# A change to a kernel

A Trainium2 kernel in raw Bass. Each change is traced through the code before it is run; then its result is given, and at the end why.

## The inputs

From the reference program:

~~~python
D_MODEL = 2048
BATCH = 1
SEQ = 256
DEPTH = 2
HEAD_DIM = 128
ATTN_WIDTH = D_MODEL // 2
N_Q_HEADS = ATTN_WIDTH // HEAD_DIM
N_KV_HEADS = max(1, N_Q_HEADS // 4)
GQA_GROUP = N_Q_HEADS // N_KV_HEADS
KV_WIDTH = N_KV_HEADS * HEAD_DIM
WINDOW = 128
BLOCK = 128
GMLP_WIDTH = D_MODEL - ATTN_WIDTH
GMLP_HEAD_DIM = 128
N_GMLP_HEADS = GMLP_WIDTH // GMLP_HEAD_DIM
CHUNK = 128
IN_WIDTH = ATTN_WIDTH + 2 * KV_WIDTH + 2 * GMLP_WIDTH
D_FF = 5632
CONV_WIDTH = 3
ROPE_THETA = 10000.0
EPS = 1e-6
MASK_VALUE = -1e30
DEPTH_2 = 1
CTX_LEN = 256
GRID_W = 64
N_MOD = 6
D_MIX = D_MODEL
HY_W = D_MIX // 2
HY_GROUPS = 8
HY_ORDER = 2
HY_PROJ = (HY_ORDER + 1) * HY_W
HY_CONV = 3
HY_POS_EMB = 33
HY_FILT_H = 64
HY_TARGET = 1e-2
HY_FAST = 0.3
HY_SLOW = 1.5
SSD_W = D_MIX - HY_W
SSD_HEADDIM = 64
SSD_HEADS = SSD_W // SSD_HEADDIM
SSD_GROUPS = 2
SSD_HPG = SSD_HEADS // SSD_GROUPS
SSD_STATE = 128
SSD_CONV = 3
SSD_CHUNK = 128
SSD_XBC = SSD_W + 2 * SSD_GROUPS * SSD_STATE
def setup_inputs(seed=0):
    out = dict(first_inputs(seed))
    for name, value in second_inputs(seed + 1).items():
        if name != "x":
            out[name + "_2"] = value
    return out
def setup_inputs(seed=0):
    import zlib
    import numpy as np
    out = dict(_drawn_inputs(seed))
    spreads = {}
    factors = {'norm1_g': 3.058,
     'q_norm_g': 8.0,
     'k_norm_g': 8.0,
     'sink': 8.0,
     'sgu_ln_g': 8.0,
     'sgu_ln_b': 8.0,
     'b_s': 7.067,
     'attn_out_g': 5.664,
     'sgu_out_g': 5.943,
     'norm2_g': 5.311,
     'conv_b': 8.0,
     'ctx_2': 6.403,
     'c_ctx_2': 8.0,
     'norm1_w_2': 11.172,
     'hy_conv_b_2': 37.171,
     'filt_freq_2': 2.672,
     'hy_norm_w_2': 56.856,
     'ssd_conv_b_2': 64.0,
     'ssd_d_2': 64.0,
     'ssd_norm_w_2': 56.0,
     'norm2_w_2': 11.215}
    for name, (base, spread) in spreads.items():
        noise = np.random.default_rng([zlib.crc32(name.encode()), seed]).standard_normal(out[name].shape)
        drawn = base * np.exp(spread * noise) if base else spread * noise
        out[name] = jnp.asarray(drawn.astype(out[name].dtype))
    for name, factor in factors.items():
        out[name] = (out[name] * factor).astype(out[name].dtype)
    return out
~~~

## The kernel

This version passes the check below. Parts that the changes do not touch are left out, as marked.

~~~python
import math
import numpy as np
D, TOK, TT, P = 2048, 256, 2, 128
KT = D // P
CH = 512
NS = 4
HD, NQ, NKV = 128, 8, 2
DFF = 5632
FT = DFF // P
NPAIR = DFF // CH
EPS = 1e-6
HYW = SSW = 1024
HY_EMB, HY_HID = 33, 64
NH, PH = 16, 64
# ... lines 15 to 20 left out
    pos = np.arange(TOK)
# ... lines 22 to 43 left out
def program(nc, t, out):
# ... lines 45 to 57 left out
    def sbt(name, shape, dtype=F32, at=None):
        return sb(name, shape, dtype, at)[0]
# ... lines 60 to 62 left out
        r, at = sb(f"w_raw{s}", [P, 4, CH])
# ... lines 64 to 66 left out
        r, at = sb(f"w_hi{s}", [P, 4, CH], F32R)
# ... lines 68 to 72 left out
    band, at_band = sb("band_sb", [P, TT, TOK])
# ... lines 74 to 79 left out
    st = lambda n, k: sbt(n, [P, k])
# ... lines 81 to 93 left out
    half_rstd = sbt("half_rstd", [P, 2, TT])
# ... lines 95 to 101 stand in the diff
    in_h, U = sb("in_h", [P, KT, TOK], F32R)
    in_l = sbt("in_l", [P, KT, TOK], F32R)
    ARENA = base[0]
    a = ARENA
    def ar(name, shape, dtype=F32):
        nonlocal a
        r = sbt(name, shape, dtype, a)
        a += 4 * int(np.prod(shape[1:]))
        return r
# ... lines 111 to 115 left out
    gv = ar("gv", [P, TT, 1024])
    gu = ar("gu", [P, TT, 1024])
# ... lines 118 to 124 stand in the diff
    qkT = ar("qkT", [P, 10, TOK])
    gated = sbt("gated", [P, TT, 1024], at=at_qkT)
    at_s0 = a
    s0 = ar("scores0", [P, TT, 4, TOK])
# ... lines 129 to 134 stand in the diff
    rope_t = sbt("rope_t", [P, 2, TT, 4, 64], at=at_pT)
    ln_g = ar("ln_g", [P, 1024])
    ln_b = ar("ln_b", [P, 1024])
    wsT = ar("wsT", [P, 8, P])
    attn_end = a
    ah = sbt("ah", [P, FT, TOK], F32R, at=U)
    a = U + 4 * FT * TOK
    at_a = a
    act = ar("act", [P, FT, TOK])
    al = sbt("al", [P, FT, TOK], F32R, at=at_a)
# ... lines 145 to 152 stand in the diff
    in_f = sbt("in_f", [P, KT, TOK], at=at(16))
    hc_h = sbt("hc_h", [P, KT, TOK], F32R, at(32))
    hc_f = sbt("hc_f", [P, KT, TOK], at=at(48))
# ... lines 156 to 162 stand in the diff
    cvB = [sbt(f"cvB{i}", [P, 4, TOK], at=at(74 + 4 * i)) for i in range(2)]
# ... lines 164 to 214 left out
    w_free = [[sem(f"w_free{s}_{h}") for h in range(2)] for s in range(NS)]
    acc_free = [sem(f"acc_free{p}") for p in range(2)]
# ... lines 217 to 227 left out
    ah_s, al_s = sem("ah_s"), sem("al_s")
# ... lines 229 to 242 left out
    sin_arg, sin_s, filt_s, filtered = sem("sin_arg"), sem("sin_s"), sem("filt_s"), sem("filtered")
# ... lines 244 to 268 stand in the diff
    U_VA, U_F, U_PB, U_VB = 30, 32, 36, 40
    U_AT, U_GT, U_N2, U_UP = 42, 46, 50, 58
# ... lines 271 to 304 stand in the diff
    w_o2 = t["w_o"].rearrange("l r n -> (l r) n")
    w_up2 = t["w_up"].rearrange("l r n -> (l r) n")
    w_dn2 = t["w_down"].rearrange("l r n -> (l r) n")
    w_ada2 = t["w_ada_2"][0]
# ... lines 309 to 313 left out
    DT = 3
    SHARED = 4
    FIRST = [0, 4, 8, 12] + [13 + 5 * c for c in range(8)]
# ... lines 317 to 321 left out
    s_hyb, s_fw = (OUT0 + 2) % NS, (OUT0 + 3) % NS
# ... lines 323 to 329 stand in the diff
    def ring(n, q=0):
        return n % NS, q * 8 + (R2 + n // NS)
# ... lines 332 to 338 left out
    order = ["tab", "tab2"] + [("ctx", i) for i in range(8)] + [("x", i) for i in range(8)]
# ... lines 340 to 348 left out
    UNITS = numbered(order, UL + 2)
# ... lines 350 to 371 left out
    USES = {u: (p, 2 * AL[p] + 1 + i) for p in range(2) for i, u in enumerate(uses[p])}
# ... lines 373 to 392 left out
    def _(sp):
        def piece(src, s, r, n=4):
            for h in range(2):
                ks = slice(2 * h, min(2 * h + 2, n))
                sp.wait_ge(w_free[s][h], r)
                sp.dma_start(raw[s][:, ks], src[:, ks]).then_inc(w_loaded[s][h], 16)
# ... lines 399 to 406 left out
        for l in range(2):
# ... lines 408 to 414 left out
            sp.dma_start(staged[0:88, 1], layer_rows("conv_b", l, 88)).then_inc(staged_in, 16)
# ... lines 416 to 424 stand in the diff
                    ):
                        sp.dma_start(dst, src.rearrange("o (h d) -> o h d", h=2).to_broadcast([P, 2, 64])).then_inc(params, 16)
                    for dst, name, n in ((sink, "sink", NQ), (ln_g, "sgu_ln_g", 1024), (ln_b, "sgu_ln_b", 1024)):
# ... lines 428 to 452 stand in the diff
        sp.wait_ge(t_full[1], unit(1, U_TAB + 1)[1])
# ... lines 454 to 474 left out
        for j, (col, _, _) in enumerate(CHUNKS):
# ... lines 476 to 551 left out
    def _(act_):
        def split_hi(s, r, n=4):
            for h in range(2):
                ks = slice(2 * h, min(2 * h + 2, n))
                act_.wait_ge(w_loaded[s][h], r * 16)
                nc.scalar.activation(hi[s][:, ks], raw[s][:, ks], ACT.Copy).then_inc(w_hi[s][h], 1)
# ... lines 558 to 573 left out
        def x_squares(count, p, c):
            act_.drain()
            act_.wait_ge(acc_free[p], count)
            for i in range(TT):
                square_sum(x_sb[:, i, ds(c * CH, CH)], x_parts[:, i, ds(c, 1)]).then_inc(x_sq, 1)
# ... lines 579 to 591 left out
        for l in range(2):
            act_.wait_ge(t_full[0], unit(l, U_TAB)[1])
            nc.scalar.activation(table[:, 0:T_CB], tb[0][:, 0:T_CB], ACT.Copy)
            nc.scalar.activation(table[:, T_CB:T_CW], tb[0][:, P:P + 88], ACT.Copy).then_inc(t_free[0], 1)
            act_.wait_ge(t_full[1], unit(l, U_TAB)[1])
            nc.scalar.activation(table[:, T_CW:].rearrange("p (k f) -> p k f", k=3),
                                 tb[1][:, 0:3 * P].rearrange("p (k f) -> p k f", k=3)[:, :, 0:88], ACT.Copy).then_inc(t_free[1], 1)
            act_.drain()
            gained_hi(l, U_N1, 0, KT, T_N1)
# ... lines 601 to 609 stand in the diff
                        act_.wait_ge(t_full[b], k)
                        nc.scalar.activation(wsT[:, 4 * i:4 * i + 4].rearrange("p h q -> p (h q)"), tb[b][:], ACT.Copy).then_inc(t_free[b], 1)
                if c == 4:
                    for i in range(TT):
                        b, k = unit(l, U_QKB + i)
                        act_.wait_ge(t_full[b], k)
                        nc.scalar.activation(qkT[:, 4:8, i * P:(i + 1) * P], tb[b][:].rearrange("p (h q) -> p h q", h=4), ACT.Copy).then_inc(t_free[b], 1)
                if c in (5, 6):
                    g = c - 5
                    act_.wait_ge(smax, l * 2 + g + 1)
                    for i in range(TT):
                        for h in range(4):
                            nc.scalar.activation(scores[g][:, i, h], scores[g][:, i, h], ACT.Exp,
# ... lines 623 to 635 stand in the diff
                        act_.wait_ge(t_full[b], k)
                        nc.scalar.activation(qkT[:, 8:10, i * P:(i + 1) * P], tb[b][:, 0:256].rearrange("p (h q) -> p h q", h=2), ACT.Copy).then_inc(t_free[b], 1)
                if c == 5:
                    for i in range(4):
# ... lines 640 to 646 stand in the diff
                        nc.scalar.activation(qk[:, i, 8:10].rearrange("p h d -> p (h d)"), src[:, 0:256], ACT.Copy).then_inc(acc_free[p], 1)
                        nc.scalar.activation(v_sb[:, i], src[:, 256:512], ACT.Copy).then_inc(acc_free[p], 1)
                    elif c < 3:
                        nc.scalar.activation(qk[:, i, 2 * c:2 * c + 4].rearrange("p h d -> p (h d)"), src[:], ACT.Copy).then_inc(acc_free[p], 1)
                    else:
                        dst = gv if c < 5 else gu
                        o = CH * ((c - 3) % 2)
                        nc.scalar.activation(dst[:, i, o:o + CH], src[:], ACT.Gelu_apprx_tanh).then_inc(acc_free[p], 1)
# ... lines 655 to 669 left out
# ... lines 670 to 683 stand in the diff
                for u in range(2):
                    act_.wait_ge(t_full[u], tk)
                    if c == 0 and u == 0:
                        act_.wait_ge(act_s, l * NPAIR + j + 1)
                    for f in range(2 * u, 2 * u + 2):
# ... lines 689 to 702 stand in the diff
                split_up(3)
                split_up(4)
                split_up(5)
                product_done(3)
                for k in range(TT):
                    nc.scalar.activation(y[0][:, k], acc[0][k][:], ACT.Copy).then_inc(acc_free[0], 1)
                split_up(6)
                centre(j, 0)
                split_up(7)
                for u in range(2):
                    act_.wait_ge(t_free[u], tk + 1)
                nc.scalar.activation(cv[0][:], cv[0][:], ACT.Silu).then_inc(silu_s, 1)
                split_up(8)
                split_up(9)
                product_done(7)
# ... lines 718 to 743 stand in the diff
            for h in range(2):
                act_.wait_ge(w_loaded[s][h], r * 16)
                v = (lambda w: dt_view(w, h)) if n == FIRST[DT] else lambda w: w[:, 2 * h:2 * h + 2]
                nc.scalar.activation(v(hi[s]), v(raw[s]), ACT.Copy).then_inc(w_hi[s][h], 1)
# ... lines 748 to 774 left out
        for u, at_, n in (("tab", V_N1, V_CW), ("tab2", V_CW, 108)):
# ... lines 776 to 860 left out
        for name, kt0, col in (("ssd", 8, V_SSD), ("hy", 0, V_HY)):
# ... lines 862 to 908 left out
    def _(dve):
        def split_lo(s, r, n=4):
            for h in range(2):
                ks = slice(2 * h, min(2 * h + 2, n))
                dve.wait_ge(w_hi[s][h], r)
                nc.vector.tensor_tensor(lo[s][:, ks], raw[s][:, ks], hi[s][:, ks].bitcast(F32), ALU.subtract).then_inc(w_lo[s][h], 1)
# ... lines 915 to 924 left out
        def normalise(l, k, sq):
# ... lines 926 to 928 left out
            nc.vector.tensor_scalar(x_ss[:], x_ss[:], 1.0 / D, EPS, ALU.mult, ALU.add).then_inc(stat, 1)
# ... lines 930 to 943 stand in the diff
                nc.vector.tensor_tensor(at, at, acc[p][i][:], ALU.add).then_inc(acc_free[p], 1)
        nc.vector.memset(staged[:], 0.0).then_inc(staged_clear, 1)
        for s in range(NS):
            for h in range(2):
                dve.sem_inc(w_free[s][h], 1)
# ... lines 949 to 955 left out
        def c_sums(dst, src, k0, n):
            for k in range(n):
# ... lines 958 to 962 left out
# ... lines 963 to 974 stand in the diff
                    else:
                        a = nc.vector.scalar_tensor_tensor(ada_sum[v][:], raw[s][:, k], c, ada_sum[v][:], ALU.mult, ALU.add)
            a.then_inc(w_hi[s][half], 1)
            dve.drain().then_inc(w_lo[s][half], 1)
# ... lines 979 to 984 stand in the diff
            gained_lo(l, U_N1, 0, KT, T_N1, 0)
            a0, a1 = l * AL[0] + 1, l * AL[1] + 1
# ... lines 987 to 1037 left out
            def spatial(i):
                for u in range(2):
                    b, k = unit(l, U_F + 2 * i + u)
                    dve.wait_ge(t_full[b], k)
                    nc.vector.tensor_tensor(gated[:, i, u * CH:(u + 1) * CH].rearrange("p (h d) -> p h d", h=4),
# ... lines 1043 to 1050 stand in the diff
                        nc.vector.tensor_tensor(rope_c[:, w], cos[:].unsqueeze(2).to_broadcast([P, TT, 2, 64]),
                                                gqk[:, w].unsqueeze(1).to_broadcast([P, TT, 2, 64]), ALU.mult)
# ... lines 1053 to 1055 left out
                if c == 2:
                    dve.wait_ge(acc_free[1], a1 + 4)
# ... lines 1058 to 1061 left out
                if c == 3:
                    dve.wait_ge(acc_free[0], a0 + 4)
                    head_sums(4, 4, 12, 1.0, HD * EPS).then_inc(stat, 1)
                if c == 6:
                    dve.wait_ge(rstd, l * 7 + 4)
                    for i in range(TT):
                        nc.vector.tensor_scalar(gv[:, i], gv[:, i], ln_mv[:, i, 0:1], ln_rstd[:, i:i + 1], ALU.subtract, ALU.mult)
                    dve.drain()
# ... lines 1070 to 1076 stand in the diff
                    rope(4, 4, 0).then_inc(roped_s, 1)
                if c == 5:
                    dve.wait_ge(rstd, l * 7 + 3)
                    scale_scores(1, 0)
# ... lines 1081 to 1087 stand in the diff
                    dve.drain()
# ... lines 1089 to 1092 left out
                if c == 5:
# ... lines 1094 to 1100 stand in the diff
                if c == 5:
                    maxima(1)
                    dve.wait_ge(acc_free[0], a0 + 6)
                    dve.wait_ge(acc_free[1], a1 + 6)
# ... lines 1105 to 1120 left out
            for m in range(2):
# ... lines 1122 to 1127 left out
                for i in range(TT):
# ... lines 1129 to 1142 stand in the diff
                cid = val(dve, l * (8 * NPAIR) + j * 8)
# ... lines 1144 to 1155 left out
            def finish_pair(j):
                outer_taps(j, 1)
# ... lines 1158 to 1226 stand in the diff
                dve.wait_ge(w_hi[s][h], r)
                v = (lambda w: dt_view(w, h)) if n == FIRST[DT] else lambda w: w[:, 2 * h:2 * h + 2]
                nc.vector.tensor_tensor(v(lo[s]), v(raw[s]), v(hi[s]).bitcast(F32), ALU.subtract).then_inc(w_lo[s][h], 1)
# ... lines 1230 to 1256 left out
        def taps2(n, s):
# ... lines 1258 to 1260 left out
            for u in range(tiles_of((n, s)) // 2):
                b, _ = UNITS["F", n, s, u]
# ... lines 1263 to 1586 left out
    def _(pe):
        def product(p, s, r, ah_, al_, k0, n, ktn):
            for k in range(n):
                kt = k0 + k
                if k % 2 == 0:
                    pe.wait_ge(w_lo[s][k // 2], r)
                for i in range(TT):
                    tok = slice(i * P, (i + 1) * P)
                    nc.tensor.matmul(acc[p][i][:], ah_[:, kt, tok], hi[s][:, k], start=(kt == 0), stop=False)
                    nc.tensor.matmul(acc[p][i][:], ah_[:, kt, tok], lo[s][:, k], start=False, stop=False)
# ... lines 1597 to 1606 stand in the diff
            last.then_inc(ada_post, 1)
# ... lines 1608 to 1629 left out
        for l in range(2):
# ... lines 1631 to 1635 left out
            def inputs_ready(u_end):
                for u in (u_end - 2, u_end - 1):
                    b, k = unit(l, u)
                    pe.wait_ge(t_free[b], k + 1)
# ... lines 1640 to 1670 left out
            inputs_ready(U_N1 + 8)
# ... lines 1672 to 1682 stand in the diff
# ... lines 1683 to 1721 left out
# ... lines 1722 to 1735 stand in the diff
            turn_normed1(l, U_N2)
            def turn_chunk(j, c):
                pe.wait_ge(acc_free[c], l * AL[c] + j * 2 + (reads[c] + 2))
                for u in range(2):
                    pe.wait_ge(t_free[u], l * (UL // 2) + j * 2 + (U_UP // 2 + 2 + c))
                    for f in range(2 * u, 2 * u + 2):
                        for i in range(TT):
# ... lines 1743 to 1752 stand in the diff
                    if n == 0:
# ... lines 1754 to 1760 stand in the diff
                    if n == 4:
                        turn_chunk(j, 0)
            inputs_ready(U_UP)
# ... lines 1764 to 1785 stand in the diff
                pe.wait_ge(w_lo[s][h], r)
                if n == FIRST[DT]:
                    wh, wl, ks = dt_view(hi[s], h), dt_view(lo[s], h), range(KT // 2)
                else:
                    wh, wl, ks = hi[s][:, 2 * h:2 * h + 2], lo[s][:, 2 * h:2 * h + 2], range(2)
# ... lines 1791 to 2081 left out
~~~

## The check

Each version is built for the chip and then run in the instruction-level simulator with its race detector on. The run must end, and the outputs must be finite and agree with the reference within bounds. A version can fail by a data race, a semaphore race, a deadlock, NaN or inf, wrong values, a read of memory that it has not written, or a refusal by the build. The simulator fills memory that was never written with NaN and refuses most reads of bytes that still belong to an earlier tile.

## Change 1, to the kernel above

~~~diff
--- before.py
+++ after.py
@@ -95,7 +95,9 @@
     table2 = sbt("table2", [P, 192])
     scale2 = sbt("scale2", [P, 3, KT])
     c_parts, c_ss, c_rstd = sbt("c_parts", [P, TT, 4]), st("c_ss", TT), st("c_rstd", TT)
-    dt_b, a_log, d_res = st("dt_b", 32), st("a_log", 32), st("d_res", NH)
+    dt_b = sbt("dt_b", [P, 32], at=at_band + 1280)
+    a_log = sbt("a_log", [P, 32], at=at_band + 1408)
+    d_res = sbt("d_res", [P, NH], at=at_band + 1792)
     filt = sbt("filt", [HY_HID, 3])
     not_first = st("not_first_sb", 1)
     ss2, rstd2 = sbt("ss2", [P, 2, 16]), sbt("rstd2", [P, 2, 16])
@@ -118,7 +120,6 @@
     x_diag = sbt("x_diag", [P, TT, P], at=at_gv)
     rope_c = ar("rope_c", [P, 2, TT, 2, 64])
     rope_s = ar("rope_s", [P, 2, TT, 2, 64])
-    gqk = ar("gqk", [P, 2, 2, 64])
     at_roped = a
     roped = ar("roped", [P, TT, 10, HD])
     at_qkT = a
@@ -129,6 +130,7 @@
     scores = [s0, sbt("scores1", [P, TT, 4, TOK], at=at_roped)]
     squares = sbt("squares", [P, TT, 4, HD], at=at_s0)
     ws_raw = sbt("ws_raw", [P, 8, P], at=at_s0)
+    gqk = sbt("gqk", [P, 2, 2, 64], at=at_s0 + 6144)
     junk_attn = sbt("junk_attn", [P, CH], at=at_s0 + 4096)
     at_pT = a
     pT = ar("pT", [P, TT, 4, TT, P])
@@ -145,8 +147,9 @@
     y = [ar(f"y{i}", [P, TT, CH]) for i in range(2)]
     cv = [ar(f"conv{i}", [P, 4, TOK]) for i in range(2)]
     a = max(a, attn_end)
-    at_junk2 = a
-    a += 4 * CH
+    at_sum0 = a
+    at_junk2 = a + 4 * CH
+    a += 8 * CH
     assert a <= nc.sbuf_usable_end, (a, nc.sbuf_usable_end)
     junk = sbt("junk", [P, CH], at=attn_end - 4 * 8 * P)
     at = lambda kb: U + int(kb * 1024)
@@ -156,7 +159,7 @@
     hc_l = sbt("hc_l", [P, KT, TOK], F32R, at(48))
     diag = sbt("diag", [P, 2, TT, P], at=at(64))
     ctx_first = sbt("ctx_first", [P, TT, D], at=at_s0)
-    ada_sum = [sbt("ada_sum0", [P, CH], at=at(108)), sbt("ada_sum1", [P, CH], at=at_junk2)]
+    ada_sum = [sbt("ada_sum0", [P, CH], at=at_sum0), sbt("ada_sum1", [P, CH], at=at_junk2)]
     ada_last = [sbt(f"ada_last{i}", [P, CH], at=at(60 + 2 * i)) for i in range(2)]
     ctx_sb = sbt("ctx_sb", [P, TT, D], at=at(88))
     yB = [sbt(f"yB{i}", [P, TT, CH], at=at(66 + 4 * i)) for i in range(2)]
@@ -244,25 +247,38 @@
     abs_s = sem("abs_s")
     yf_s, conv_s, gdiag_s = sem("yf_s"), sem("conv_s"), sem("gdiag_s")
     hid_hi, hid_sq, final_s = sem("hid_hi"), sem("hid_sq"), sem("final_s")
-    UP_ADA = ((4, 2), (4, 4))
-    UP_ORDER = {
-        2: ["p0", "p1", "p2", "a0", "p3", "p4", "p5", "p6", "a1", "p7"],
-        4: ["p0", "p1", "a0", "p2", "p3", "a1", "p4", "p5", "a2", "p6", "p7", "a3"],
-    }
-    DN_ADA = ((False, True, True, False), (False, True, True, True))
-    DN_ORDER = {
-        False: [f"p{i}" for i in range(12)],
-        True: ["p0", "p1", "a0", "p2", "p3", "p4", "a1", "p5", "p6", "p7", "a2", "p8", "p9", "p10", "a3", "p11"],
-    }
-    R_IN, R_O, R_UP = 0, 7, 11
-    UP_PIECES = [[8 + n for n in UP_ADA[l]] for l in range(2)]
-    R_DN = [R_UP + (UP_PIECES[l][0] + (NPAIR - 1) * UP_PIECES[l][1]) // NS for l in range(2)]
-    DN_R = [[sum(len(DN_ORDER[a]) for a in DN_ADA[l][:c]) // NS for c in range(5)] for l in range(2)]
-    RL = [R_DN[l] + DN_R[l][4] for l in range(2)]
-    LAYER_R = [0, RL[0], RL[0] + RL[1]]
-    ADA_UP = [0, 8]
-    ADA_DN = [ADA_UP[l] + 1 + (NPAIR - 1) * UP_ADA[l][1] // 4 for l in range(2)]
-    assert ADA_DN[0] + sum(DN_ADA[0]) == ADA_UP[1] and ADA_DN[1] + sum(DN_ADA[1]) == 22
+    IN_ORDER = [
+        ["p0", "p1", "a0", "p2", "a1", "p3"], ["p0", "p1", "p2", "a2", "p3"], ["p0", "p1", "p2", "p3"], ["p0", "p1", "p2", "p3"],
+        ["p0", "p1", "p2", "a3", "p3"], ["p0", "p1", "p2", "a4", "p3"], ["p0", "p1", "p2", "a5", "p3"],
+    ]
+    O_ORDER = [["p0", "p1", f"a{6 + c}", "p2", "p3"] for c in range(4)]
+    UP_ORDER = ["p0", "p1", "p2", "a0", "p3", "p4", "p5", "p6", "a1", "p7"]
+    DN_ORDER = [
+        ["p0", "p1", f"a{32 + 3 * c}", "p2", "p3", "p4", f"a{33 + 3 * c}", "p5", "p6", "p7", f"a{34 + 3 * c}", "p8", "p9", "p10"] for c in range(4)
+    ]
+    ADA_LAYER, ADA_SINGLE, ADA_UP = 11, 10, 12
+    ADA_BOTH = 8
+    UP_L = len(UP_ORDER)
+    PRODUCT_AT, ADA_AT, UP_AT, at_ = {}, {}, [], 0
+    for l in range(2):
+        for stage, orders in (("in", IN_ORDER), ("o", O_ORDER), ("up", None), ("dn", DN_ORDER)):
+            if orders is None:
+                UP_AT.append(at_)
+                for n in range(2):
+                    PRODUCT_AT[l, "up", 0, n] = at_ + UP_ORDER.index(f"p{n}")
+                at_ += NPAIR * UP_L
+                continue
+            for c, order in enumerate(orders):
+                for what in order:
+                    if what[0] == "p":
+                        PRODUCT_AT[l, stage, c, int(what[1:])] = at_
+                    else:
+                        ADA_AT[l, int(what[1:])] = at_
+                    at_ += 1
+    RING1 = at_
+    assert RING1 % NS == 0 and 2 * UP_L % NS == 0
+    for n in range(2):
+        PRODUCT_AT[2, "in", 0, n] = RING1 + n
     U_TAB, U_N1, U_WS = 0, 2, 10
     U_QKA, U_QKB = 12, 16
     U_SA, U_SB, U_PA = 18, 22, 26
@@ -271,34 +287,35 @@
     UL = U_UP + 4 * NPAIR
     assert UL % 2 == 0
     AL = [8 + 4 + 2 * NPAIR + 2, 8 + 4 + 2 * NPAIR + 6]
-    DN_SIZES = [4] * 8 + [3] * 4
-    DN_AT = [sum(DN_SIZES[:i]) for i in range(12)]
+    DN = FT // 4
     IN_COLS = [0, 1024, 512, 2560, 3072, 1536, 2048]
     T_N1, T_N2, T_AO, T_GO, T_BS, T_CB, T_CW = 0, 16, 32, 40, 48, 56, 144
     def unit(l, u):
         return u % 2, l * (UL // 2) + u // 2 + 2
-    def rnd(l, r):
-        return LAYER_R[l] + r + 1
-    def up_piece(na, n):
-        return UP_ORDER[na].index(f"p{n}") if n < 8 else 8 + na + (n - 8)
-    def down_piece(ada, i):
-        return DN_ORDER[ada].index(f"p{i}") if i < 12 else len(DN_ORDER[ada]) + (i - 12)
+    def place(pos):
+        return pos % NS, pos // NS + 1
+    def product_place(l, stage, c, n):
+        return place(PRODUCT_AT[l, stage, c, n])
+    def later_place(l, stage, c, n, ahead):
+        count, last = {"in": (4, 7), "o": (4, 4), "dn": (DN, 4)}[stage]
+        c, n = c + (n + ahead) // count, (n + ahead) % count
+        if c == last:
+            l, stage, c = {"in": (l, "o", 0), "o": (l, "up", 0), "dn": (l + 1, "in", 0)}[stage]
+        return product_place(l, stage, c, n)
+    def up_place(off, rb, what):
+        pos = off + (UP_ORDER.index(what) if what in UP_ORDER else UP_L + UP_ORDER.index(f"p{int(what[1:]) - 8}"))
+        return pos % NS, rb + pos // NS
     def val(engine, v):
         return v if isinstance(v, int) else engine.snap(v)
     def up_iterations(engine, l, pair):
-        n0, n1 = UP_PIECES[l]
-        pair(0, None, rnd(l, R_UP), 0, UP_ADA[l][0], ADA_UP[l], 0, None)
+        pair(0, None, UP_AT[l] % NS, UP_AT[l] // NS + 1, l * ADA_LAYER + ADA_SINGLE // 4, 2, None)
+        at0 = UP_AT[l] + UP_L
         with engine.Fori(0, (NPAIR - 1) // 2) as jj:
             j = engine.snap(jj * 2 + 1)
-            rb = engine.snap(jj * (2 * n1 // NS) + (rnd(l, R_UP) + n0 // NS))
-            if UP_ADA[l][1] == 2:
-                i = engine.snap(jj + (ADA_UP[l] + 1))
-                pair(j, engine.snap(jj * 2), rb, 0, 2, i, 0, engine.snap(jj + ADA_UP[l]))
-                pair(engine.snap(jj * 2 + 2), j, rb, n1, 2, i, 2, None)
-            else:
-                i = engine.snap(jj * 2 + (ADA_UP[l] + 1))
-                pair(j, engine.snap(jj * 2), rb, 0, 4, i, 0, engine.snap(jj * 2 + ADA_UP[l]))
-                pair(engine.snap(jj * 2 + 2), j, rb, n1, 4, engine.snap(jj * 2 + (ADA_UP[l] + 2)), 0, i)
+            rb = engine.snap(jj * (2 * UP_L // NS) + (at0 // NS + 1))
+            i = engine.snap(jj + (l * ADA_LAYER + ADA_UP // 4))
+            pair(j, engine.snap(jj * 2), at0 % NS, rb, i, 0, engine.snap(jj + (l * ADA_LAYER + ADA_UP // 4 - 1)))
+            pair(engine.snap(jj * 2 + 2), j, at0 % NS + UP_L, rb, i, 2, None)
     def rows(w, r0, n, c0, width=CH):
         return w[ds(r0, n * P), ds(c0, width)].rearrange("(k p) n -> p k n", p=P)
     w_in2 = t["w_in"].rearrange("l r n -> (l r) n")
@@ -323,7 +340,7 @@
     hy_b = sbt("hy_b", [P, 2, HYW], at=at_raw[s_hyb])
     fw3 = [sbt(f"fw3_{o}", [HY_HID, 2 * HYW], at=(at_raw, at_hi)[o][s_fw]) for o in range(2)]
     idft = sbt("idft_sb", [P, 2, TT, TOK], at=at_hi[s_hyb])
-    R2 = rnd(2, 0)
+    R2 = RING1 // NS + 1
     ADA2 = {FIRST[j] + 2: (22 + (j - SHARED) // 4, (j - SHARED) % 4) for j in range(SHARED, 12)}
     def pieces_of(j):
         return [(FIRST[j] + i, q) for i, q in enumerate([0] if j == DT else range(4) if j < SHARED else (0, 1, None, 2, 3))]
@@ -416,9 +433,15 @@
             for k in range(3):
                 src = t["conv_w"].rearrange("l k n -> (l k) n")[ds(l * 3 + k, 1)].rearrange("o (r p) -> (o r) p", p=P)
                 sp.dma_start(staged[0:88, 2 + k], src).then_inc(staged_in, 16)
+            def ada_load(a):
+                piece(rows(w_ada2, a % 4 * CH, 4, (l * ADA_LAYER + a // 4) * CH), *place(ADA_AT[l, a]))
             for c, col in enumerate(IN_COLS):
-                for s in range(NS):
-                    piece(rows(w_in2, l * D + s * CH, 4, col), s, rnd(l, R_IN + c))
+                for what in IN_ORDER[c]:
+                    n = int(what[1:])
+                    if what[0] == "p":
+                        piece(rows(w_in2, l * D + n * CH, 4, col), *product_place(l, "in", c, n))
+                    else:
+                        ada_load(n)
                 if c == 0:
                     for dst, src in (
                         (gqk[:, 0], t["q_norm_g"][ds(l, 1)]), (gqk[:, 1], t["k_norm_g"][ds(l, 1)]),
@@ -428,25 +451,28 @@
                         sp.dma_start(dst[:], t[name][ds(l, 1)].to_broadcast([P, n])).then_inc(params, 16)
                     sp.wait_ge(x_sq, 16)
                     sp.dma_start(ws_raw[:], t["w_s"][ds(l, 1)].rearrange("o h p q -> p (o h) q")).then_inc(params, 16)
-            with sp.Fori(0, 4) as c:
-                for s in range(NS):
-                    piece(rows(w_o2, l * D + s * CH, 4, c * CH), s, rnd(l, R_O) + c)
-            def load_pair(j, _, rb, off, na, i, q0, __):
-                for pos, what in enumerate(UP_ORDER[na]):
-                    n, s, r = int(what[1]), (off + pos) % NS, rb + (off + pos) // NS
+            for c in range(4):
+                for what in O_ORDER[c]:
+                    n = int(what[1:])
                     if what[0] == "p":
-                        piece(rows(w_up2, l * D + n % 4 * CH, 4, j * CH + n // 4 * DFF), s, r)
+                        piece(rows(w_o2, l * D + n * CH, 4, c * CH), *product_place(l, "o", c, n))
                     else:
-                        piece(rows(w_ada2, (q0 + n) * CH, 4, i * CH), s, r)
+                        ada_load(n)
+            def load_pair(j, _, off, rb, i, q0, __):
+                for what in UP_ORDER:
+                    n = int(what[1:])
+                    if what[0] == "p":
+                        piece(rows(w_up2, l * D + n % 4 * CH, 4, j * CH + n // 4 * DFF), *up_place(off, rb, what))
+                    else:
+                        piece(rows(w_ada2, (q0 + n) * CH, 4, i * CH), *up_place(off, rb, what))
             up_iterations(sp, l, load_pair)
             for c in range(4):
-                ada = DN_ADA[l][c]
-                for pos, what in enumerate(DN_ORDER[ada]):
-                    n, s, r = int(what[1:]), pos % NS, rnd(l, R_DN[l] + DN_R[l][c]) + pos // NS
+                for what in DN_ORDER[c]:
+                    n = int(what[1:])
                     if what[0] == "p":
-                        piece(rows(w_dn2, l * DFF + DN_AT[n] * P, DN_SIZES[n], c * CH), s, r, DN_SIZES[n])
+                        piece(rows(w_dn2, l * DFF + n * CH, 4, c * CH), *product_place(l, "dn", c, n))
                     else:
-                        piece(rows(w_ada2, n * CH, 4, (ADA_DN[l] + sum(DN_ADA[l][:c])) * CH), s, r)
+                        ada_load(n)
         sp.wait_ge(act_s, 2 * NPAIR + 1)
         sp.dma_start(ctx_sb[:], t["ctx_2"][0].rearrange("(t p) d -> p t d", p=P)).then_inc(ctx_in, 16)
         sp.wait_ge(t_full[0], unit(1, U_TAB)[1])
@@ -601,9 +627,8 @@
             a0 = l * AL[0] + 1
             for c in range(7):
                 p = c % 2
-                r = rnd(l, R_IN + c)
-                split_hi(2, r)
-                split_hi(3, r)
+                split_hi(*later_place(l, "in", c, 0, 2))
+                split_hi(*later_place(l, "in", c, 1, 2))
                 if c == 1:
                     for i in range(2):
                         b, k = unit(l, U_WS + i)
@@ -623,13 +648,13 @@
                                                  bias=neg_max[:, g, i, h:h + 1], accum_out=sums[:, g, i, h:h + 1])
                     nc.scalar.activation(sink_exp[:, g], sink_less[:, g], ACT.Exp)
                     act_.drain().then_inc(expd, 1)
-                split_hi(0, r + 1)
+                split_hi(*later_place(l, "in", c, 2, 2))
                 if c == 3:
                     for i in range(TT):
                         b, k = unit(l, U_QKA + i)
                         act_.wait_ge(t_full[b], k)
                         nc.scalar.activation(qkT[:, 0:4, i * P:(i + 1) * P], tb[b][:].rearrange("p (h q) -> p h q", h=4), ACT.Copy).then_inc(t_free[b], 1)
-                split_hi(1, r + 1)
+                split_hi(*later_place(l, "in", c, 3, 2))
                 if c == 3:
                     for i in range(TT):
                         b, k = unit(l, U_QKA + 2 + i)
@@ -640,7 +665,8 @@
                         b, k = unit(l, U_PA + i)
                         act_.wait_ge(t_full[b], k)
                         nc.scalar.activation(pT[:, i // 2, 2 * (i % 2):2 * (i % 2) + 2].rearrange("p h k q -> p (h k q)"), tb[b][:], ACT.Copy).then_inc(t_free[b], 1)
-                act_.wait_ge(w_free[3][1], r + 1)
+                sl, r = product_place(l, "in", c, 3)
+                act_.wait_ge(w_free[sl][1], r + 1)
                 for i in range(TT):
                     src = acc[p][i]
                     if c == 1:
@@ -670,14 +696,10 @@
             act_.drain().then_inc(half_sq, 1)
             gained_hi(l, U_AT, 0, 8, T_AO)
             gained_hi(l, U_GT, 8, 8, T_GO)
-            with act_.Fori(0, 2) as cp:
-                for q in range(2):
-                    r = act_.snap(cp * 2 + rnd(l, R_O + q))
-                    split_hi(2, r)
-                    split_hi(3, r)
-                    split_hi(0, r + 1)
-                    split_hi(1, r + 1)
-                    x_squares(l * AL[q] + cp * 2 + (1 + 8 + 2), q, cp * 2 + q)
+            for c in range(4):
+                for n in range(4):
+                    split_hi(*later_place(l, "o", c, n, 2))
+                x_squares(l * AL[c % 2] + c // 2 * 2 + (1 + 8 + 2), c % 2, c)
             gained_hi(l, U_N2, 0, KT, T_N2)
             def centre(j, c):
                 tk = l * (UL // 2) + j * 2 + (U_UP // 2 + 2 + c)
@@ -689,14 +711,13 @@
                         at = j * 4 + (44 * c + f)
                         nc.scalar.activation(cv[c][:, f], tb[u][:, (f % 2) * TOK:(f % 2 + 1) * TOK], ACT.Identity,
                                              scale=table[:, ds(at + (T_CW + 88), 1)], bias=table[:, ds(at + T_CB, 1)]).then_inc(conv_id, 1)
-            def up_pair(j, before, rb, off, na, i, q0, total):
+            def up_pair(j, before, off, rb, i, q0, total):
                 tk = val(act_, l * (UL // 2) + j * 2 + (U_UP // 2 + 2))
                 def split_up(n):
-                    pos = off + up_piece(na, n)
-                    split_hi(pos % NS, rb + pos // NS)
+                    split_hi(*up_place(off, rb, f"p{n}"))
                 def product_done(n):
-                    pos = off + up_piece(na, n)
-                    act_.wait_ge(w_free[pos % NS][1], rb + (pos // NS + 1))
+                    sl, r = up_place(off, rb, f"p{n}")
+                    act_.wait_ge(w_free[sl][1], r + 1)
                 split_up(2)
                 if before is not None:
                     centre(before, 1)
@@ -718,26 +739,20 @@
                 for k in range(TT):
                     nc.scalar.activation(y[1][:, k], acc[1][k][:], ACT.Copy).then_inc(acc_free[1], 1)
             up_iterations(act_, l, up_pair)
-            def split_down(c, i):
-                pos = down_piece(DN_ADA[l][c], i)
-                split_hi(pos % NS, rnd(l, R_DN[l] + DN_R[l][c]) + pos // NS, (DN_SIZES + [4, 4])[i])
-            for i in range(12):
-                k, n = DN_AT[i], DN_SIZES[i]
+            for i in range(DN):
+                ks = slice(4 * i, 4 * i + 4)
                 if i == 1:
                     centre(NPAIR - 1, 1)
                 if i == 0:
                     act_.wait_ge(act_s, l * NPAIR + NPAIR)
-                if k + n > FT - 4 and DN_AT[i - 1] + DN_SIZES[i - 1] <= FT - 4:
+                if i == DN - 1:
                     act_.wait_ge(act_s, l * NPAIR + NPAIR + 1)
-                nc.scalar.activation(ah[:, k:k + n], act[:, k:k + n], ACT.Copy).then_inc(ah_s, 1)
-                if i < 10:
-                    split_down(0, i + 2)
-            split_down(0, 12)
-            split_down(0, 13)
+                nc.scalar.activation(ah[:, ks], act[:, ks], ACT.Copy).then_inc(ah_s, 1)
+                split_hi(*later_place(l, "dn", 0, i, 2))
             x_squares(l * AL[0] + (1 + 8 + 4 + 2 * NPAIR + 2), 0, 0)
             for c in range(1, 4):
-                for i in range(2, 14):
-                    split_down(c, i)
+                for i in range(DN):
+                    split_hi(*later_place(l, "dn", c, i, 2))
                 x_squares(l * AL[1] + c * 2 + (1 + 8 + 4 + 2 * NPAIR), 1, c)
         def split_hi2(n, q=0):
             s, r = ring(n, q)
@@ -930,14 +945,14 @@
             dve.wait_ge(rstd, l * 7 + k)
             for i in range(TT):
                 nc.vector.tensor_scalar(x_diag[:, i], ident[:], x_rstd[:, i:i + 1], None, ALU.mult).then_inc(xn_ready, 1)
-        def modulate(l, i):
+        def modulate(i, both):
             dve.wait_ge(ada_post, i + 1)
-            if l == 0:
+            if both:
                 nc.vector.tensor_tensor(mod[:, ds(i * 4, 4)], side[0][:, 0:8].rearrange("p (f c) -> p f c", c=2),
                                         b_ada[:, ds(i * 4, 4)].unsqueeze(2).to_broadcast([P, 4, 2]), ALU.add).then_inc(ada_mod, 1)
             else:
                 nc.vector.tensor_tensor(mod[:, ds(i * 4, 4), 0], side[0][:, 0:4], b_ada[:, ds(i * 4, 4)], ALU.add).then_inc(ada_mod, 1)
-        def add_to_x(r, s, p, c):
+        def add_to_x(s, r, p, c):
             dve.wait_ge(w_free[s][1], r + 1)
             for i in range(TT):
                 at = x_sb[:, i, ds(c * CH, CH)]
@@ -963,12 +978,12 @@
                 if k < n - 1:
                     dve.drain()
             return a
-        def ada_half(l, s, r, q, half):
+        def ada_half(s, r, q, half, vectors):
             for k in range(2 * half, 2 * half + 2):
                 dve.drain()
                 if k == 2 * half:
                     dve.wait_ge(w_loaded[s][half], r * 16)
-                for v in range(2 - l):
+                for v in range(vectors):
                     c = silu_c[:, v, 4 * q + k:4 * q + k + 1]
                     if 4 * q + k == 0:
                         a = nc.vector.tensor_scalar(ada_sum[v][:], raw[s][:, k], c, None, ALU.mult)
@@ -979,6 +994,11 @@
             dve.sem_inc(w_free[s][half], 1)
             if (q, half) == (3, 1):
                 dve.sem_inc(ada_sums, 1)
+        def ada(l, a, half):
+            i, q = l * ADA_LAYER + a // 4, a % 4
+            if (q, half) == (0, 0) and i > 0:
+                modulate(i - 1, i - 1 < ADA_BOTH)
+            ada_half(*place(ADA_AT[l, a]), q, half, 2 if i < ADA_BOTH else 1)
         dve.wait_ge(consts, 64)
         for l in range(2):
             normalise(l, 1, l * 24 + 8)
@@ -1043,8 +1063,9 @@
                                             tb[b][:].rearrange("p (h d) -> p h d", h=4),
                                             table[:, T_BS + 4 * u:T_BS + 4 * u + 4].unsqueeze(2).to_broadcast([P, 4, HD]), ALU.add).then_inc(t_free[b], 1)
             for c in range(7):
-                r = rnd(l, R_IN + c)
-                split_lo(2, r)
+                split_lo(*later_place(l, "in", c, 0, 2))
+                if c == 0:
+                    ada(l, 0, 0)
                 if c == 1:
                     dve.wait_ge(params, l * 96 + 96)
                     for w in range(2):
@@ -1070,7 +1091,13 @@
                     nc.vector.tensor_tensor(gv[:], gv[:], ln_g[:].unsqueeze(1).to_broadcast([P, TT, 1024]), ALU.mult)
                     dve.drain()
                     nc.vector.tensor_tensor(gv[:], gv[:], ln_b[:].unsqueeze(1).to_broadcast([P, TT, 1024]), ALU.add).then_inc(vn_s, 1)
-                split_lo(3, r)
+                if c == 0:
+                    ada(l, 0, 1)
+                split_lo(*later_place(l, "in", c, 1, 2))
+                if c == 0:
+                    ada(l, 1, 0)
+                if c in (1, 4, 5, 6):
+                    ada(l, {1: 2, 4: 3, 5: 4, 6: 5}[c], 0)
                 if c == 2:
                     rope(0, 4, 0).then_inc(roped_s, 1)
                 if c == 3:
@@ -1081,7 +1108,11 @@
                 if c == 6:
                     denominators(0)
                     attended(0)
-                split_lo(0, r + 1)
+                if c == 0:
+                    ada(l, 1, 1)
+                split_lo(*later_place(l, "in", c, 2, 2))
+                if c in (1, 4, 5, 6):
+                    ada(l, {1: 2, 4: 3, 5: 4, 6: 5}[c], 1)
                 if c == 2:
                     dve.wait_ge(rstd, l * 7 + 2)
                     nc.vector.tensor_tensor(qk[:, :, 8:10], qk[:, :, 8:10], k_rstd.unsqueeze(3).to_broadcast([P, TT, 2, HD]), ALU.mult)
@@ -1094,7 +1125,7 @@
                     scale_scores(1, 1)
                 if c == 6:
                     spatial(0)
-                split_lo(1, r + 1)
+                split_lo(*later_place(l, "in", c, 3, 2))
                 if c == 4:
                     scale_scores(0, 1)
                     maxima(0)
@@ -1129,14 +1160,12 @@
                     nc.vector.tensor_scalar(src[:, i], src[:, i], half_rstd[:, m, i:i + 1], None, ALU.mult).then_inc(half_s, 1)
             gained_lo(l, U_AT, 0, 8, T_AO, 16)
             gained_lo(l, U_GT, 8, 8, T_GO, 24)
-            with dve.Fori(0, 2) as cp:
-                for q in range(2):
-                    r = dve.snap(cp * 2 + rnd(l, R_O + q))
-                    split_lo(2, r)
-                    split_lo(3, r)
-                    split_lo(0, r + 1)
-                    split_lo(1, r + 1)
-                    add_to_x(r, 3, q, cp * 2 + q)
+            for c in range(4):
+                for n in range(4):
+                    split_lo(*later_place(l, "o", c, n, 2))
+                    if n in (1, 2):
+                        ada(l, 6 + c, n - 1)
+                add_to_x(*product_place(l, "o", c, 3), c % 2, c)
             normalise(l, 7, l * 16 + 24)
             gained_lo(l, U_N2, 0, KT, T_N2, 32)
             def outer_taps(j, c):
@@ -1158,69 +1187,47 @@
                 dve.drain()
                 dve.wait_ge(silu_s, l * NPAIR + j + 1)
                 nc.vector.tensor_tensor(act[:, ds(j * 4, 4)], cv[0][:], cv[1][:], ALU.mult).then_inc(act_s, 1)
-            def up_pair(j, before, rb, off, na, i, q0, total):
+            def up_pair(j, before, off, rb, i, q0, total):
                 def split_up(n):
-                    pos = off + up_piece(na, n)
-                    split_lo(pos % NS, rb + pos // NS)
-                def ada(m, half):
-                    pos = off + UP_ORDER[na].index(f"a{m}")
-                    ada_half(l, pos % NS, rb + pos // NS, q0 + m, half)
+                    split_lo(*up_place(off, rb, f"p{n}"))
+                def ada_up(m, half):
+                    if total is not None and (m, half) == (0, 0):
+                        modulate(total, l == 0)
+                    ada_half(*up_place(off, rb, f"a{m}"), q0 + m, half, 2 - l)
                 split_up(2)
                 if before is not None:
                     finish_pair(before)
-                if total is not None:
-                    modulate(l, total)
-                ada(0, 0)
+                ada_up(0, 0)
                 split_up(3)
-                ada(0, 1)
+                ada_up(0, 1)
                 split_up(4)
-                if na == 4:
-                    ada(1, 0)
                 split_up(5)
-                if na == 4:
-                    ada(1, 1)
                 split_up(6)
                 outer_taps(j, 0)
-                ada(na // 2, 0)
+                ada_up(1, 0)
                 split_up(7)
-                ada(na // 2, 1)
-                if na == 4:
-                    split_up(8)
-                    ada(3, 0)
-                    split_up(9)
-                    ada(3, 1)
-                else:
-                    split_up(8)
-                    split_up(9)
+                ada_up(1, 1)
+                split_up(8)
+                split_up(9)
             up_iterations(dve, l, up_pair)
-            def split_down(c, i):
-                pos = down_piece(DN_ADA[l][c], i)
-                split_lo(pos % NS, rnd(l, R_DN[l] + DN_R[l][c]) + pos // NS, (DN_SIZES + [4, 4])[i])
-            for i in range(12):
-                k, n = DN_AT[i], DN_SIZES[i]
-                dve.wait_ge(ah_s, l * 12 + i + 1)
-                nc.vector.tensor_tensor(al[:, k:k + n], act[:, k:k + n], ah[:, k:k + n].bitcast(F32), ALU.subtract).then_inc(al_s, 1)
+            for i in range(DN):
+                ks = slice(4 * i, 4 * i + 4)
+                dve.wait_ge(ah_s, l * DN + i + 1)
+                nc.vector.tensor_tensor(al[:, ks], act[:, ks], ah[:, ks].bitcast(F32), ALU.subtract).then_inc(al_s, 1)
                 if i == 1:
                     finish_pair(NPAIR - 1)
-                    modulate(l, ADA_DN[l] - 1)
-                if i < 10:
-                    split_down(0, i + 2)
-            split_down(0, 12)
-            split_down(0, 13)
-            add_to_x(rnd(l, R_DN[l] + 2), 3, 0, 0)
+                split_lo(*later_place(l, "dn", 0, i, 2))
+                if i in (4, 5, 6, 7, 8, 9):
+                    ada(l, 32 + (i - 4) // 2, i % 2)
+            add_to_x(*product_place(l, "dn", 0, DN - 1), 0, 0)
             for c in range(1, 4):
-                r = rnd(l, R_DN[l] + DN_R[l][c])
-                for i in range(2, 14):
-                    if i == 13:
-                        if DN_ADA[l][c]:
-                            modulate(l, ADA_DN[l] + sum(DN_ADA[l][:c]))
-                        add_to_x(r + DN_R[l][c + 1] - DN_R[l][c] - 1, 3, 1, c)
-                    split_down(c, i)
-                    if DN_ADA[l][c] and i in (2, 5, 8, 11):
-                        m = (i - 2) // 3
-                        pos = DN_ORDER[True].index(f"a{m}")
-                        for half in range(2):
-                            ada_half(l, pos % NS, r + pos // NS, m, half)
+                for i in range(DN):
+                    if i == DN - 1:
+                        add_to_x(*product_place(l, "dn", c, DN - 1), 1, c)
+                    split_lo(*later_place(l, "dn", c, i, 2))
+                    if i in (1, 2, 4, 5, 7, 8):
+                        ada(l, 32 + 3 * c + (i - 1) // 3, (i - 1) % 3)
+        modulate(2 * ADA_LAYER - 1, False)
         def split_lo2(n):
             s, r = ring(n)
             for h in range(2):
@@ -1597,10 +1604,10 @@
                     last = nc.tensor.matmul(acc[p][i][:], al_[:, kt, tok], hi[s][:, k], start=False, stop=(kt == ktn - 1))
                 if k % 2 == 1 or k == n - 1:
                     last.then_inc(w_free[s][k // 2], 1)
-        def ada_total(l, i):
+        def ada_total(i, both):
             pe.wait_ge(ada_mod, i + 1)
             pe.wait_ge(ada_sums, i + 1)
-            n = 2 - l
+            n = 2 if both else 1
             for f in range(4):
                 for c in range(n):
                     last = nc.tensor.matmul(side[0][:, n * f + c:n * f + c + 1], ada_sum[c][:, f * P:(f + 1) * P], one[:], start=True, stop=True)
@@ -1672,11 +1679,12 @@
             reads = [1, 1]
             for c in range(7):
                 p = c % 2
-                r = rnd(l, R_IN + c)
                 pe.wait_ge(acc_free[p], l * AL[p] + reads[p])
                 reads[p] += 4 if c == 1 else 2
                 for s in range(NS):
-                    product(p, s, r, in_h, in_l, 4 * s, 4, KT)
+                    product(p, *product_place(l, "in", c, s), in_h, in_l, 4 * s, 4, KT)
+                    if (c, s) == (5, 0):
+                        ada_total(l * ADA_LAYER, l == 0)
                     if (c, s) == (1, 0):
                         pe.wait_ge(params, l * 96 + 96)
                         for i in range(2):
@@ -1722,14 +1730,15 @@
             turn_features(l, U_AT, attn, 8)
             pe.wait_ge(half_s, l * 4 + 4)
             turn_features(l, U_GT, gated, 8)
-            with pe.Fori(0, 2) as cp:
-                for q in range(2):
-                    r = pe.snap(cp * 2 + rnd(l, R_O + q))
-                    if q == 0:
-                        inputs_ready(U_GT + 4)
-                    pe.wait_ge(acc_free[q], l * AL[q] + cp * 2 + reads[q])
-                    for s in range(NS):
-                        product(q, s, r, in_h, in_l, 4 * s, 4, KT)
+            for c in range(4):
+                q = c % 2
+                if c == 0:
+                    inputs_ready(U_GT + 4)
+                pe.wait_ge(acc_free[q], l * AL[q] + c // 2 * 2 + reads[q])
+                for s in range(4):
+                    product(q, *product_place(l, "o", c, s), in_h, in_l, 4 * s, 4, KT)
+                    if (c, s) == (2, 0):
+                        ada_total(l * ADA_LAYER + 1, l == 0)
             reads[0] += 4
             reads[1] += 4
             pe.wait_ge(xn_ready, l * 4 + 4)
@@ -1743,10 +1752,9 @@
                             at = (f % 2) * TOK + i * P
                             last = nc.tensor.transpose(tb[u][:, at:at + P], y[c][:, i, f * P:(f + 1) * P], ident[:])
                     last.then_inc(t_full[u], 1)
-            def up_pair(j, before, rb, off, na, i, q0, total):
+            def up_pair(j, before, off, rb, i, q0, total):
                 def up_product(n):
-                    pos = off + up_piece(na, n)
-                    product(n // 4, pos % NS, rb + pos // NS, in_h, in_l, 4 * (n % 4), 4, KT)
+                    product(n // 4, *up_place(off, rb, f"p{n}"), in_h, in_l, 4 * (n % 4), 4, KT)
                 pe.wait_ge(acc_free[0], l * AL[0] + j * 2 + reads[0])
                 for n in range(4):
                     up_product(n)
@@ -1754,7 +1762,7 @@
                         if before is not None:
                             turn_chunk(before, 1)
                         if total is not None:
-                            ada_total(l, total)
+                            ada_total(total, l == 0)
                 pe.wait_ge(acc_free[1], l * AL[1] + j * 2 + reads[1])
                 for n in range(4, 8):
                     up_product(n)
@@ -1764,22 +1772,21 @@
             up_iterations(pe, l, up_pair)
             pe.wait_ge(acc_free[0], l * AL[0] + reads[0] + 2 * NPAIR)
             def down_product(p, c, i):
-                pos = down_piece(DN_ADA[l][c], i)
-                product(p, pos % NS, rnd(l, R_DN[l] + DN_R[l][c]) + pos // NS, ah, al, DN_AT[i], DN_SIZES[i], FT)
-            for i in range(12):
-                pe.wait_ge(al_s, l * 12 + i + 1)
+                product(p, *product_place(l, "dn", c, i), ah, al, 4 * i, 4, FT)
+            for i in range(DN):
+                pe.wait_ge(al_s, l * DN + i + 1)
                 down_product(0, 0, i)
                 if i == 0:
                     turn_chunk(NPAIR - 1, 1)
-                    ada_total(l, ADA_DN[l] - 1)
+                    ada_total(l * ADA_LAYER + 7, l == 0)
             reads[0] += 2 * NPAIR
             reads[1] += 2 * NPAIR
             for c in range(1, 4):
                 pe.wait_ge(acc_free[1], l * AL[1] + c * 2 + (reads[1] - 2))
-                for i in range(12):
+                for i in range(DN):
                     down_product(1, c, i)
-                    if i == 10 and DN_ADA[l][c]:
-                        ada_total(l, ADA_DN[l] + sum(DN_ADA[l][:c]))
+                    if (c, i) in ((1, 5), (2, 7), (3, DN - 1)):
+                        ada_total(l * ADA_LAYER + 7 + c, False)
         def product2(n, k0, streams, q=0, first=0, final=KT - 1):
             s, r = ring(n, q)
             for h in range(2):
~~~

### Trace

1. The hunks, in order.
 - dt_b, a_log and d_res move into `band_sb` at +1280, +1408 and +1792.
 - gqk moves from its own bytes to at_s0 + 6144.
 - ada_sum0 moves from at(108) to at_sum0, past attn_end. ada_sum1 and at_junk2 now start 2048 bytes past at_sum0.
 - The ring schedule becomes a list of positions (IN_ORDER, O_ORDER, UP_ORDER, DN_ORDER), with place(), product_place(), later_place() and up_place(). RING1 sets R2.
 - The down projection goes from 12 pieces to DN = 11 pieces of 4.
 - sp: w_ada pieces are interleaved in every stage.
 - act_: the splits follow the new places.
 - dve: modulate(i, both), ada_half(..., vectors) and a new ada(); calls in the in, o, up and dn stages.
 - pe: ada_total(i, both) in the in, o, up and dn stages.

2. dt_b, a_log and d_res in band. Band is 2 × 256 × 4 = 2048 bytes; d_res ends at 1792 + 64 = 1856, inside it. The loads of the three tiles and the last band read are in omitted lines, so the order cannot be settled here.

3. gqk. s0 holds 2·4·256·4 = 8192 bytes. squares and ws_raw take 0–4096, junk_attn 4096–6144, gqk 6144–7168: no overlap among these three ranges. ctx_first (16384 bytes at at_s0) does overlap. Is ctx_first still being read when the DMA into gqk is issued, since `sp.wait_ge(x_sq, 16)` comes only after it? Before gqk, SP issues p3 of c=0 at position 5, place(5) = (slot 1, round 2). That waits for w_free[1] ≥ 2, meaning PE has finished p1 of this layer. That product needs in_h, which ACT writes in gained_hi after the `act_.drain()` printed at the top of the layer. No ctx square appears among the printed instructions of the loop, so those squares seem to lie ahead of that drain; the lines themselves are omitted. For layer 1 the same wait puts gqk after every layer 0 product. The reads at c=1 precede the DVE score writes. Closes as far as the print goes.

4. Space. The arena loses 1024 (gqk), gains 2048 (second sum), and 320 bytes leave the fixed part: about +704 bytes. The total cannot be formed, because lines are omitted; the growth is small.

5. Ring arithmetic. IN lengths are 6+5+4+4+5+5+5 = 34, O is 4·5 = 20, UP is 11·10 = 110, DN is 4·14 = 56: 220 per layer, RING1 = 440, a multiple of 4. Layer 0 up starts at 54: off 2, rb 14. Position 54 is slot 2, round 14, which agrees. at0 = 64: off 0, rb = 5jj + 17; the second pair has off 10, and position 74 is slot 2, round 19 = 17 + 10//4, which agrees. The last pair's p8 falls on 164, which is dn p0. Closes.

6. Can the in stage stall? At c=0 the positions are p0 0, p1 1, a0 2, p2 3, a1 4, p3 5. DVE splits p2, takes a0 whole around p3's split, then a1. Next p0 is position 6 in slot 2, which needs a0 freed; DVE has freed it before that split. In c=1, a2 is index 3 and the next use of its slot is index 7 (c=2's p2); DVE consumes a2 at n=1 and n=2 of c=1, earlier. Closes.

7. The o stage: p0 p1 a p2 p3. The slot of a (index 2) is needed again by index 6, the next p1, which is split at n=3. DVE consumes a at n=1 and n=2. For ada(0, 8, 0), modulate(1) waits for ada_post 2, posted by PE after product (o, 2, 0), whose weights were split at c=1. Closes. In up, a0 is index 3 and its slot returns at index 7 (p6); DVE does a0 around split_up(3). a1 at index 8 returns at index 12, the next pair's p2, after ada_up(1, 1). Closes.

8. The dn stage, c = 0, layer 0. It starts at position 164, a multiple of 4, so slot = index mod 4:
p0 0, p1 1, a32 2, p2 3, p3 4, p4 5, a33 6, p5 7, p6 8, p7 9, a34 10, p8 11, p9 12, p10 13.
Slot 2 carries a32 (166, round 42), then a33 (170, round 43). SP loads in this order, and `piece` does `sp.wait_ge(w_free[s][h], r)` before each half. For a33 this is w_free[2] ≥ 43, which needs a32 released. When is a32 released?

9. Its release is DVE's `dve.sem_inc(w_free[s][half], 1)` inside ada_half; no product sits in slot 2 between 166 and 170, so PE cannot give it. The DVE loop is
`split_lo(*later_place(l, "dn", 0, i, 2))` then `if i in (4, 5, 6, 7, 8, 9): ada(l, 32 + (i - 4) // 2, i % 2)`.
By hand: i=0 splits p2; i=1 finishes the last pair and splits p3; i=2 splits p4; i=3 splits p5; i=4 would split p6 and only then run ada(0, 32, 0); i=5 would split p7 and run the second half.

10. Does p5 reach SBUF before i=4? p5 is index 7, position 171, behind a33 in SP's program. SP stands at a33's first half, waiting for w_free[2][0] ≥ 43. So w_loaded for p5 is never raised. ACT at i=3 waits in `act_.wait_ge(w_loaded[s][h], r * 16)` for p5. DVE at i=3 waits in `dve.wait_ge(w_hi[s][h], r)` for the same piece. DVE cannot reach i=4, where the release is. The cycle is SP → DVE (a32) → ACT (p5) → SP.

11. Could an extra count on w_free[2] let SP through? It starts at 1 from the initial `dve.sem_inc`, and each consumer adds one: a product through its last matmul, an ada half through DVE. That gives round r after r − 1 uses, the rule on which every other round of the ring relies. At that point 41 uses are complete and the value is 42; 43 needs a32. No spare count exists. PE finishes at most p0–p4, which free slots 0, 1 and 3 only. ACT adds nothing to w_free.

12. Is it confined to c = 0? For c ≥ 1, `if i in (1, 2, 4, 5, 7, 8)` takes the first ada piece at i=1 and i=2, before p5 at i=3. There the order closes. The c = 0 list starts three trips later, and that is the fault.

13. The later totals. In dn, `ada_total(l * ADA_LAYER + 7 + c, False)` passes both=False for i = 8, 9, 10 in layer 0, writing side columns f. DVE uses `i < ADA_BOTH` (8), so one vector, and modulate(8, False) reads `side[0][:, 0:4]` as f = 0..3. The two agree. Execution does not get that far.

14. Weighing. The cycle of steps 8–11 is in dn c=0 and depends on no timing, since each of the three engines waits in its own program order. No earlier stall or race follows from the printed lines; band's new aliases remain unseen. The forecast is that the run stops in layer 0's down projection, with SP, ACT and DVE waiting on each other.

Verdict before the run: it deadlocks (chance of passing: 2 in 100).

### Result

The version deadlocked.

~~~text
DeadlockException: Deadlock detected!
simulate(): machine quiescent with 35 timeline(s) still parked — deadlock:
  core 0 I-12742: parked on SemWait { wait: SyncWait { sync_type: semaphore, id: 165, ant_name: Some("al_s"), wait_mode: sem_ge_imm, wait_value: Some(5), wait_reg: None }, receive_overhead_ns: 12 }
  core 0 I-2542: parked on SemWait { wait: SyncWait { sync_type: semaphore, id: 146, ant_name: Some("stat"), wait_mode: sem_ge_imm, wait_value: Some(8), wait_reg: None }, receive_overhead_ns: 35 }
  core 0 I-3425: parked on SemWait { wait: SyncWait { sync_type: semaphore, id: 106, ant_name: Some("w_loaded3_0"), wait_mode: sem_ge_imm, wait_value: Some(688), wait_reg: None }, receive_overhead_ns: 8 }
[cut]
~~~

## Trying a fix

Steps 8 to 11 found it: `w_loaded3_0` ≥ 688 is 43 · 16, the first half of p5 at position 171 in slot 3, and `al_s` ≥ 5 is PE's wait for DVE's trip i=4, the trip that first consumes a32.

~~~diff
--- before.py
+++ after.py
@@ -1218,6 +1218,6 @@
                     finish_pair(NPAIR - 1)
                 split_lo(*later_place(l, "dn", 0, i, 2))
-                if i in (4, 5, 6, 7, 8, 9):
-                    ada(l, 32 + (i - 4) // 2, i % 2)
+                if i in (1, 2, 4, 5, 7, 8):
+                    ada(l, 32 + (i - 1) // 3, (i - 1) % 3)
             add_to_x(*product_place(l, "dn", 0, DN - 1), 0, 0)
             for c in range(1, 4):
~~~

a32 is now released at i=2, before p5 at i=3; a33 by i=5, before p8 at i=6; a34 by i=8, before the next column's p0 at i=9. The `modulate(7, True)` at i=1 waits for a post that PE makes after product 0, so no new cycle forms. What weighs against it is the second phase, where `band_sb` and the moved sums meet left-out lines. Chance of passing: 60 in 100.

The patched version passed the check.

The run confirms that starting `a32` at i=1 ends the deadlock. The patch cures the fault: each release now precedes the split that stands behind it, and no wait is added or loosened. It keeps the whole change and gives up three trips of slack before `modulate(7, True)` waits for PE. Moving the `a` pieces in `DN_ORDER[0]` is another place, untried. The second phase's aliases passed but were not tested alone; the patched version was not run on a chip.

## Why change 1 failed

The rule comes from the order of `piece` in SP's program: an in-order consumer must release a slot before it waits for a piece loaded behind that slot's next use. Before the change, `DN_ADA` began with `False` for both layers, so the first column block carried no `w_ada` piece, and where they were present `i in (2, 5, 8, 11)` took `a0` before the split of `p5`.

The Trainium skill's page on debugging hangs lists unsatisfiable semaphore waits as a cause, so a chip would hang too (not run).

The trace in hindsight. The forecast was right. Steps 8 to 10 decided it, and they hold.

Step 6 is false in "takes a0 whole around p3's split": in the c = 0 branch both halves of `a0` come before the split of `p3`, and `a1` comes after it. `a0` is still freed before the split of the next `p0`, so that step's conclusion holds.

Steps 2 and 3 rested on left-out lines. The patched version keeps both aliases, so the check accepts them.

To carry over. When extra pieces are interleaved into an in-order load ring, list each extra piece's slot and its next use, and check that the consumer releases it before waiting for any piece loaded behind that next use.
